# A change to a kernel

A Trainium2 kernel in raw Bass. Each change is traced through the code before it is run; then its result is given, and at the end why.

## The inputs

From the reference program:

~~~python
D_MODEL = 1024
BATCH = 1
SEQ = 256
DEPTH = 2
GRID_W = 64
CTX_LEN = 256
EPS = 1e-6
MLSTM_HEADS = 8
MLSTM_DQK = 64
MLSTM_DV = 64
MLSTM_CONV = 3
MLSTM_CHUNK = 64
DIFF_HEADS = 4
DIFF_DQK = 64
DIFF_DV = 128
ROPE_BASE = 10000.0
Q_BLOCK = 128
CONV_WIDTH = 31
D_FF = 2816
N_EXPERTS = 8
TOP_K = 2
D_FF_EXPERT = 2816
MOE_BLOCK = 128
MQK = MLSTM_HEADS * MLSTM_DQK
MV = MLSTM_HEADS * MLSTM_DV
MG = 4 * MLSTM_HEADS
DQK = DIFF_HEADS * 2 * DIFF_DQK
DVW = DIFF_HEADS * DIFF_DV
OFF_MQ = 0
OFF_MK = OFF_MQ + MQK
OFF_MV = OFF_MK + MQK
OFF_MO = OFF_MV + MV
OFF_MG = OFF_MO + MV
OFF_DQ = OFF_MG + MG
OFF_DK = OFF_DQ + DQK
OFF_DV = OFF_DK + DQK
IN0_WIDTH = OFF_DV + DVW
MIX0_WIDTH = MV + DVW
F32 = jnp.float32
HEAD_DIM = 64
DSA_HEADS = 4
DSA_TOPK = 256
IDX_HEADS = 8
IDX_DIM = 32
FOX_HEADS = 6
NSA_HEADS = 6
NSA_KV_GROUPS = 2
NSA_HPG = NSA_HEADS // NSA_KV_GROUPS
NSA_CMP_LEN = 32
NSA_CMP_STRIDE = 16
NSA_SEL_BLOCK = 64
NSA_SEL_N = 16
NSA_WINDOW = 512
NSA_Q_BLOCK = 64
def setup_inputs(seed=0):
    out = dict(first_inputs(seed))
    for name, value in second_inputs(seed + 1).items():
        if name != "x":
            out[name + "_2"] = value
    return out
def setup_inputs(seed=0):
    import zlib
    import numpy as np
    out = dict(_drawn_inputs(seed))
    spreads = {}
    factors = {'l0_mlstm_norm_g': 3.632,
     'l0_lambda_q2': 2.957,
     'l1_conv_pw1_b': 4.3,
     'l1_conv_dw_b': 3.715,
     'l1_conv_ln_b': 3.53,
     'l1_conv_pw2_b': 3.745,
     'l1_ffn_post_g': 4.037,
     'b_ada_2': 8.0,
     'cmp_pe_2': 8.0,
     'ln_g_2': 3.985,
     'ln_b_2': 3.884}
    for name, (base, spread) in spreads.items():
        noise = np.random.default_rng([zlib.crc32(name.encode()), seed]).standard_normal(out[name].shape)
        drawn = base * np.exp(spread * noise) if base else spread * noise
        out[name] = jnp.asarray(drawn.astype(out[name].dtype))
    for name, factor in factors.items():
        out[name] = (out[name] * factor).astype(out[name].dtype)
    return out
~~~

## The kernel

This version passes the check below. Parts that the changes do not touch are left out, as marked.

~~~python
from contextlib import ExitStack
import math
import numpy as np
import concourse.bass as bass
from concourse import mybir
F32 = mybir.dt.float32
ALU = mybir.AluOpType
ACT = mybir.ActivationFunctionType
AX = mybir.AxisListType.X
P = 128
D = 1024
KT = D // P
T = 256
C = 256
TT = T // P
FF = 2816
FT = FF // P
NE = 8
# ... lines 19 to 24 stand in the diff
LN_EPS = 1e-5
ALPHA = (2.0 * 2) ** 0.25
LAM_INIT = 0.8 - 0.6 * math.exp(-0.3 * 0)
NC = 15
TOPK = 64
CAP = 98
RANK_CAPS = (98, 88, 80, 72, 64, 64, 64)
RANK_ORDER = (0, 6, 1, 2, 5, 3, 4)
HALF = 64
PLACES = [(0, HALF)] + [(1 + r, RANK_CAPS[r]) for r in RANK_ORDER]
FEW = [n == HALF for _c, n in PLACES]
STEPS = sorted(set(RANK_CAPS), reverse=True)
LARGER = [sum(n > step for n in RANK_CAPS) for step in STEPS]
LAYERS = 2
MOD_CH = 6 * D // P // 2
MOD_FIRST = 8
IN0_CH = 15
IN0_UNITS = ("gates", "", "mq0", "mk0", "mq1", "mk1", "mq2", "mk2", "mq3", "mk3", "mv0", "", "mv1", "", "dq0", "dk0", "dv0", "",
             "dq1", "dk1", "om0", "om1", "dq2", "dk2", "dv1", "", "dq3", "dk3", "om2", "om3")
OUT_CH = KT * KT // BLOCKS
FFN_CH = 3 * KT * FT // BLOCKS
PW1_CH = 2 * OUT_CH
ADA_CH = 3 * D // P // 2
EXPERT_CH = FFN_CH
IN2_CH = 17
CMP_CH = 4
L2_CH = IN2_CH + CMP_CH + OUT_CH
L2_UNITS = ("qi0", "qi1", "ki", "kw", "t2", "", "kc", "vc", "t1", "", "c0", "", "ks", "small", "c1", "", "qn0", "qn1", "c2", "", "c3", "",
            "qn2", "sg5", "sg6", "sg7", "t0", "", "qf0", "kf0", "qf1", "kf1", "qf2", "kf2", "sg2", "kd", "sg3", "qd0", "sg4", "qd1",
            "sg0", "sg1")
L2_BESIDE = ("t0", "t1", "", "qf0", "kf0", "", "qf1", "kf1", "", "qf2", "kf2", "sg2", "kd", "sg3", "qd0", "sg4", "qd1", "sg0", "", "sg1",
             "", "", "", "")
PRE_CH = MOD_CH + IN0_CH + OUT_CH + FFN_CH + MOD_CH + LAYERS * ADA_CH + PW1_CH + OUT_CH
STREAM_CH = PRE_CH + NE * EXPERT_CH + LAYERS * L2_CH
HOMES = (6144, 10752, 13104, 15968)
# ... lines 60 to 98 left out
                                   for k in range(TT)], 1)
    t["iota"] = np.broadcast_to(np.arange(CAP)[None, :], (P, CAP))
    t["caps"] = np.broadcast_to(np.array(STEPS + LARGER)[None, :], (P, 2 * len(STEPS)))
    t["one_of"] = np.zeros((P, 63), np.float32)
    t["one_of"][:, 31] = 1.0
    return t
def offsets(widths):
    at, out = 0, {}
    for n, w in widths:
        out[n] = (at, w)
        at += w
    return out, at
CONST_W = [("ones", P), ("ident", P), ("sel", 2), ("rot_ax", P), ("rot64", P), ("rot32", P), ("cos_ax", T), ("sin_ax", T),
           ("cos64", T), ("sin64", T), ("cos32", T), ("sin32", T), ("ncum", TT * T), ("cmask", 3 * P),
           ("fmask", T), ("bmask", T), ("cmpmask", TT * 16), ("iota", CAP), ("sel16", 16), ("one_of", 63), ("caps", 2 * len(STEPS))]
CONST_AT, CONST_N = offsets(CONST_W)
CONST_FIRST = 2 * P + 2
SMALL_W = [("c", 8), ("c_ctx", 8), ("mod_b0", 48), ("pre0", 8), ("post0", 8), ("gate_b", 4), ("conv_w", 24),
           ("mnorm", 4), ("lam", 4), ("dnorm", 4), ("fpre0", 8), ("fpost0", 8), ("mod_b1", 48), ("pre1", 8),
           ("post1", 8), ("pw1_b", 16), ("dw_w", 31 * 8), ("dw_b", 8), ("ln_g", 8), ("ln_b", 8), ("pw2_b", 8),
           ("fpre1", 8), ("fpost1", 8), ("router", 64), ("c2", 8)]
SMALL_AT, SMALL_N = offsets(SMALL_W)
LAYER_W = [("b_ada", 24), ("pe_k", 32), ("pe_v", 32), ("ln_g2", 8), ("ln_b2", 8), ("b_f", 6)]
LAYER_AT, LAYER_N = offsets(LAYER_W)
def interleave(n, m):
    main, side = [], []
    for k in range(n):
        main.append(k + len(side))
        while len(side) < (k + 1) * m // n:
            side.append(k + 1 + len(side))
    return main, side
class Stream:
    def __init__(self, nc, ring, dram, sems, homes, home_sems, home_first):
        self.nc, self.ring, self.dram, self.landed = nc, ring, dram, sems
        self.homes, self.home_landed, self.home_first = homes, home_sems, home_first
        self.used = self.issued = 0
        self.total = 0
        self.base = 0
    def begin(self, base, total):
        self.used = self.issued = 0
        self.total, self.base = total, base
    def home(self, g):
        return g - self.home_first if self.home_first <= g < self.home_first + len(self.homes) else None
    def turn(self, g):
        return g if g < self.home_first else g - len(self.homes)
    def chunk(self, g):
        if self.home(g) is not None:
            return self.homes[self.home(g)]
        slot = self.turn(g) % RING
        return self.ring[:, slot * CH:(slot + 1) * CH]
# ... lines 149 to 155 stand in the diff
        t = self.turn(g) - RING
        return t if t < self.home_first else t + len(self.homes)
    def may_issue(self, g, first, end):
        if g >= self.total:
            return False
        if self.home(g) is not None:
            return first + RING >= self.home_first
        return self.before(g) is None or self.before(g) < end
    def load(self, sp, first, n, freed):
        while self.may_issue(self.issued, first, first + n):
# ... lines 166 to 172 stand in the diff
        clear_together(self.nc, self.landed + self.home_landed)
class Stage:
    left = []
    def __init__(self, nc, name, sems):
        self.nc, self.name, self.names = nc, name, sems
    def __enter__(self):
        self.stack = ExitStack()
        self.sems = {n: self.stack.enter_context(self.nc.semaphore(f"{self.name}_{n}")) for n in self.names}
        Stage.clear_left(self.nc)
        self.inner = ExitStack()
        self.block = self.inner.enter_context(self.nc.Block())
        return self.block, [self.sems[n] for n in self.names]
    def __exit__(self, *a):
        self.inner.close()
        Stage.left.append(self)
    @staticmethod
    def clear_left(nc):
        while Stage.left:
            stage = Stage.left.pop()
            clear_together(nc, list(stage.sems.values()))
            stage.stack.close()
def clear_together(nc, sems):
    numbers = sorted(s.num for s in sems)
    while numbers:
        n = 1
        while n < len(numbers) and numbers[n] == numbers[0] + n:
            n += 1
        nc.gpsimd.sem_clear(range(numbers[0], numbers[0] + n))
        numbers = numbers[n:]
class Chain:
    def __init__(self, eng, sem):
        self.eng, self.sem, self.n = eng, sem, 0
    def __call__(self, ins):
# ... lines 206 to 210 left out
    def sync(self):
        self.eng.wait_ge(self.sem, self.n)
def build(nc, a):
    ctx = ExitStack()
    with ctx:
        def sb(name, n):
            return ctx.enter_context(nc.sbuf_tensor("sb_" + name, [P, n], F32))
        ring = sb("ring", RING * CH)
# ... lines 219 to 223 left out
        XT = sb("XT", KT * T)[:, :].rearrange("p (k t) -> p k t", k=KT)
        U2 = sb("U2", KT * 2 * T)[:, :].rearrange("p (k t) -> p k t", k=KT)
        YT = sb("YT", KT * T)[:, :].rearrange("p (k t) -> p k t", k=KT)
        mod = sb("mod", 48)
        mod1 = sb("mod1", 48)
        modc = sb("modc", 16)
        adac = sb("adac", LAYERS * 24)
        coef = sb("coef", 16)
        cs = sb("cs", 24)
        rstd = sb("rstd", T)
        mean = sb("mean", T)
        lam = sb("lam", 8)
        arena = sb("arena", 18448)
        full_flag = ctx.enter_context(nc.sbuf_tensor("full_flag", [P, 1], mybir.dt.int32))
        expert_at = ctx.enter_context(nc.sbuf_tensor("expert_at", [P, 8], mybir.dt.int32))
        PS = ctx.enter_context(nc.psum_tensor("PS", [P, 8, 512], F32))
        UX = U2[:, :, C:C + T]
        UC = U2[:, :, 0:C]
        def const(name):
            at, w = CONST_AT[name]
            return consts[:, at:at + w]
        def sm(name, i=0, n=None):
            at, w = SMALL_AT[name]
            return small[:, at + i:at + (w if n is None else i + n)]
        layer_now = [0]
        def lsm(name, i=0, n=None):
            at, w = LAYER_AT[name]
            at += LAYER_N * layer_now[-1]
            return all_small[:, at + i:at + (w if n is None else i + n)]
        ones, ident = const("ones"), const("ident")
        def area(at, n):
            return arena[:, at:at + n]
        landed = [ctx.enter_context(nc.semaphore(f"landed{i}")) for i in range(RING)]
        home_landed = [ctx.enter_context(nc.semaphore(f"home_landed{i}")) for i in range(len(HOMES))]
        ws = Stream(nc, ring, a["stream"], landed, [area(at, CH) for at in HOMES], home_landed, PRE_CH - OUT_CH + RING)
        late = ctx.enter_context(nc.semaphore("late_inputs"))
        def bc(ap2, k):
            return ap2.unsqueeze(1).broadcast_to([ap2.shape[0], k, ap2.shape[1]])
        class Side:
            def __init__(self, places, parts, acc_at, buffers):
                self.places, self.parts, self.buffers = places, parts, buffers
                self.vec = [v for n, v, _o, _b in parts for _ in range(n)]
                self.acc = area(acc_at, buffers * 256).rearrange("p (b n) -> p b n", b=buffers)
            def sum_rows(self, dve, link, z, acc_ready, acc_used):
                ws.wait(dve, self.places[z])
                if z >= self.buffers:
                    dve.wait_ge(acc_used[z % 4], (z - self.buffers) // 4 + 1)
                w = ws.chunk(self.places[z]).rearrange("p (n k c) -> p n k c", n=2, k=KT)
                o = self.acc[:, z % self.buffers, :].rearrange("p (n c) -> p n c", n=2)
                vec = self.vec[z]
                link(dve.tensor_scalar(o, w[:, :, 0, :], vec[:, 0:1], None, ALU.mult))
                for kt in range(1, KT):
                    ins = dve.scalar_tensor_tensor(out=o, in0=w[:, :, kt, :], scalar=vec[:, kt:kt + 1], in1=o,
                                                   op0=ALU.mult, op1=ALU.add)
                    if kt < KT - 1:
                        link(ins)
                ins.then_inc(acc_ready, 1)
            def sum_partitions(self, pe, z, acc_ready, acc_used):
                if z % 4 < 3:
                    return
                pe.wait_ge(acc_ready, z + 1)
                row = z // 4
                for g in range(4):
                    pe.matmul(PS[32 * g:32 * g + 32, 7, 0:256], const("one_of")[:, 31 - row:63 - row], self.acc[:, (z - 3 + g) % self.buffers, :],
                              start=(row == 0), stop=(z + 1 == len(self.places)), tile_position=(0, 32 * g)).then_inc(acc_used[g], 1)
            def turn(self, pe, side_copied, side_turned):
                pe.wait_ge(side_copied, 1)
                for h in range(2):
                    ins = pe.transpose(PS[:, 7, 256 + h * P:256 + (h + 1) * P], self.acc[:, 0, h * P:(h + 1) * P], ident)
                ins.then_inc(side_turned, 1)
            def finish(self, dve, acc_used, side_copied, side_turned, side_done):
# ... lines 295 to 298 left out
                rows = PS[:, 7, 256:512].rearrange("p (h g j) -> p j g h", h=2, g=4)
                at = 0
                for n, _v, out, bias in self.parts:
                    ps = rows[:, at // 4:(at + n) // 4, :, :]
                    out, bias = (None if x is None else x.rearrange("p (j g h) -> p j g h", g=4, h=2) for x in (out, bias))
                    ins = dve.tensor_copy(out, ps) if bias is None else dve.tensor_tensor(out, ps, bias, ALU.add)
                    ins.then_inc(side_done, 1)
                    at += n
        class Task:
            def __init__(self, chunk, matmuls, engine, evacuate, needs=(), serial=False, turn=False, after=(), peek=None, columned=None, banks=None):
                self.chunk, self.matmuls, self.engine, self.evacuate = chunk, matmuls, engine, evacuate
                self.needs, self.serial, self.turn, self.count = needs, serial, turn, None
                self.after, self.peek, self.columned = after, peek, columned or {}
                self.banks, self.release, self.steps, self.side_first = banks, None, {}, False
        SUM_BANKS = (0, 1)
        def project(name, n, tasks, side=None, tail=0, stores=()):
            first = ws.used
            nb = 7 if side else 8
            n_side = sum(part[0] for part in side[0]) if side else 0
# ... lines 318 to 323 left out
            for t in tasks:
# ... lines 325 to 328 left out
                if t.matmuls:
# ... lines 330 to 333 left out
                    if t.chunk is not None:
                        last[t.chunk] = len(fills)
                    if t.columned and t.chunk is not None:
# ... lines 337 to 353 left out
            with Stage(nc, name, ["chain_d", "chain_a", "bank_full", "act_done", "dve_done", "acc_ready", "acc_used0", "acc_used1",
# ... lines 355 to 360 left out
                def wait_done(eng, t):
                    eng.wait_ge(by[t.engine], t.count)
                @block.sync
                def _(sp):
                    freed = {main[k]: (by[emptied[k].engine], emptied[k].count) if k in emptied else (bank_full, last[k]) for k in range(n)}
                    freed.update({p: (acc_ready, z + 1) for z, p in enumerate(places)})
                    ws.load(sp, first, n + n_side, [freed[p] for p in range(n + n_side)])
                    for target, source, made in stores:
                        wait_done(sp, made)
                        sp.dma_start(target, source).then_inc(stored, 16)
                    if stores:
                        sp.wait_ge(stored, 16 * len(stores))
                        sp.nop()
                @block.tensor
                def _(pe):
                    z = 0
                    for j, t in enumerate(fills):
                        if j == flush:
# ... lines 379 to 381 left out
                            sd.turn(pe, side_copied, side_turned)
                        if t.chunk is not None:
                            ws.wait(pe, first + main[t.chunk])
# ... lines 385 to 389 left out
                        chunk = None if t.chunk is None else ws.chunk(first + main[t.chunk])
# ... lines 391 to 398 left out
                        else:
                            for i, (o, l, r, s, e) in enumerate(t.matmuls(bank, chunk)):
                                if i in t.steps:
                                    wait_done(pe, t.steps[i])
                                ins = pe.transpose(o, l, r) if t.turn else pe.matmul(o, l, r, start=s, stop=e)
                            ins.then_inc(bank_full, 1)
                        k = t.chunk
                        if k is not None and last[k] == j + 1 and z < k and z < n_side:
# ... lines 407 to 410 left out
                    if n_side and flush is None:
                        sd.turn(pe, side_copied, side_turned)
                def evacuate(eng, who, link):
                    z = 0
                    for t in tasks:
                        if t.engine == who:
                            if t.serial and t.count > 1:
                                eng.wait_ge(by[who], t.count - 1)
                            for other in t.after:
                                wait_done(eng, other)
                            if t.matmuls or t.peek:
                                fill = t if t.matmuls else t.peek
                                eng.wait_ge(bank_full, fill.fill)
                                for column, n_ in t.columned.items():
                                    eng.wait_ge(columns[column], n_)
                                t.evacuate(eng, PS[:, fill.banks[0], :], link).then_inc(by[who], 1)
                            else:
                                if t.side_first:
                                    for z in range(z, n_side):
                                        sd.sum_rows(eng, link, z, acc_ready, acc_used)
                                    z = n_side
                                    sd.finish(eng, acc_used, side_copied, side_turned, side_done)
                                    eng.wait_ge(side_done, len(sd.parts))
                                for need in t.needs:
                                    wait_done(eng, need)
                                t.evacuate(eng, None, link).then_inc(by[who], 1)
                        if who == "dve" and t.matmuls and t.chunk is not None and last[t.chunk] == t.fill and z < n_side:
                            sd.sum_rows(eng, link, z, acc_ready, acc_used)
                            z += 1
                    if who == "dve" and n_side and flush is None:
                        for z in range(z, n_side):
                            sd.sum_rows(eng, link, z, acc_ready, acc_used)
                        sd.finish(eng, acc_used, side_copied, side_turned, side_done)
# ... lines 444 to 474 left out
        def warm(add, func, needs=()):
            at = 6 if func == ACT.Silu else 7
            return add(None, None, "act", lambda act, bank, link: nc.scalar.activation(red[:, at:at + 1], ones[:, 0:1], func), needs)
# ... lines 478 to 482 left out
        def token_rstd(add, total, eps):
            t = add(None, None, "dve", token_sums(1.0 / D, eps, red[:, 0:2]), () if total is None else (total,))
            if total is not None:
# ... lines 486 to 488 left out
        def spread_rows(add, col, made, halves, after=()):
# ... lines 490 to 496 left out
        def squares(add, x, sq, ready):
# ... lines 498 to 502 left out
            rows = add(None, matmuls, "act", lambda act, bank, link: nc.scalar.activation(mean[:, 0:T], bank[:, 0:T], ACT.Copy),
                       columned=dict.fromkeys(range(3)))
            rows.steps = {2 * q: made[q] for q in range(KT // 2)}
            return rows
        def rstd_of_rows(add, rows, eps):
            def matmuls(bank, chunk):
                return [(bank[:, t:t + 1], mean[:, t * P:(t + 1) * P], const("sel16")[:, 0:1], True, True) for t in range(TT)]
            t = add(None, matmuls, "dve", lambda dve, bank, link: dve.tensor_scalar(red[:, 0:2], bank[:, 0:2], 1.0 / D, eps, ALU.mult, ALU.add), (rows,))
            t = add(None, None, "act", lambda act, bank, link: nc.scalar.activation(red[:, 2:4], red[:, 0:2], ACT.Sqrt), (t,))
            return add(None, None, "dve", lambda dve, bank, link: dve.reciprocal(red[:, 2:4], red[:, 2:4]), (t,))
        def add_residual(add, y, rs_made, after=()):
            out = []
            lo, hi = slice(0, KT // 2), slice(KT // 2, KT)
# ... lines 516 to 521 left out
        def modulate(add, total, tmp, weight, shift):
# ... lines 523 to 525 left out
            one, two = spread_rows(add, red[:, 2:4], made, (scale(slice(0, KT // 2)), scale(slice(KT // 2, KT))))
# ... lines 527 to 532 left out
        def center(add, x, sq, total, eps):
            t = add(None, None, "dve", token_sums(-1.0 / D, 0.0, red[:, 4:6]), () if total is None else (total,))
            if total is not None:
# ... lines 536 to 540 left out
            lo, hi = slice(0, KT // 2), slice(KT // 2, KT)
# ... lines 542 to 544 left out
        def pointwise(name, steps, prefetch=False, beside=None):
            with Stage(nc, name, ["step_done", "turned"]) as (block, (step_done, turned)):
                def run(eng, who):
                    own = 0
                    place, other = (beside or {}).get(who, (-1, None))
                    if place == 0:
                        other(eng, turned)
                    for i, (w, f) in enumerate(steps):
                        if w.rstrip("!") == who:
                            own += 1
                            assert w == who or steps[i - 1][0].rstrip("!") == who
                            if i and w == who:
                                eng.wait_ge(step_done, i)
                            f(eng).then_inc(step_done, 1)
                            if own == place:
                                other(eng, turned)
                    eng.nop()
                if prefetch:
                    @block.sync
                    def _(sp):
                        ws.load(sp, ws.used, 0, [])
# ... lines 566 to 589 left out
        def ffn(name, src, side, gate, g):
# ... lines 591 to 593 left out
            first = ws.used
            n2 = KT * FT // BLOCKS
            n_side = sum(part[0] for part in side[0])
# ... lines 597 to 600 left out
            with Stage(nc, name, ["chain", "pair_ready", "silu_ready", "hidden_done", "w2_chunk", "y_ready", "y_done",
# ... lines 602 to 606 left out
                def _(sp):
# ... lines 608 to 610 left out
                    ws.load(sp, first, FFN_CH + n_side, [freed[p] for p in range(FFN_CH + n_side)])
                @block.tensor
                def _(pe):
                    for m in range(FT):
                        ws.wait(pe, first + main[m])
                        if m >= 4:
                            pe.wait_ge(hidden_done, m - 3)
                        w = ws.chunk(first + main[m]).rearrange("p (n k c) -> p n k c", n=2, k=KT)
# ... lines 619 to 630 left out
                    for o in range(KT):
                        if o >= 3:
                            pe.wait_ge(y_done, o - 2)
                        for m in range(FT):
                            if b % BLOCKS == 0:
                                ws.wait(pe, first + main[FT + b // BLOCKS])
                            if o == 0:
                                pe.wait_ge(hidden_done, m + 1)
                            w = ws.chunk(first + main[FT + b // BLOCKS])
# ... lines 640 to 655 left out
                    sd.turn(pe, side_copied, side_turned)
# ... lines 657 to 672 left out
                    dve.tensor_tensor(coef[:, 0:8], gate, g, ALU.mult).then_inc(weights, 1)
                    for m in range(FT):
                        e = EX[:, m % 2, :]
                        dve.wait_ge(silu_ready, m + 1)
                        dve.tensor_tensor(H[:, m, :], PS[:, m % 4, T:2 * T], e, ALU.mult).then_inc(hidden_done, 1)
                        for z in sides_after(m):
                            sd.sum_rows(dve, link, z, acc_ready, acc_used)
                    for k in range(FT, FFN_CH):
                        for z in sides_after(k):
                            sd.sum_rows(dve, link, z, acc_ready, acc_used)
                    sd.finish(dve, acc_used, side_copied, side_turned, side_done)
        ws.begin(0, STREAM_CH)
        cs32 = area(10240, KT * 32).rearrange("p (k v) -> p k v", k=KT)
        rstd2 = area(10496, 2 * T)
        sq2 = area(0, KT * 2 * T).rearrange("p (k t) -> p k t", k=KT)
        xr2 = area(4096, KT * 2 * T).rearrange("p (k t) -> p k t", k=KT)
        part = area(8192, MOD_FIRST * 2 * P).rearrange("p (k n) -> p k n", k=MOD_FIRST)
        lq = sm("lam")
        with Stage(nc, "head", ["small_in", "x_in", "ctx_in", "chain", "zeroed", "vec_ready", "sq_ready", "sum_ready", "var_ready", "std_ready",
                                "lam_mult", "lam_sum", "lam_exp", "q0", "q1", "q2", "q3", "part_copied", "mod_summed", "coef_ready",
                                "scaled", "u_done"]) as (
                block, (small_in, x_in, ctx_in, chain, zeroed, vec_ready, sq_ready, sum_ready, var_ready, std_ready, lam_mult, lam_sum,
                        lam_exp, q0, q1, q2, q3, part_copied, mod_summed, coef_ready, scaled, u_done)):
            quarter = (q0, q1, q2, q3)
            U_ACT = 6
            @block.sync
            def _(sp):
                sp.dma_start(small[:, :], a["small"]).then_inc(small_in, 16)
                sp.dma_start(consts[:, 0:CONST_FIRST], a["consts"][:, 0:CONST_FIRST]).then_inc(small_in, 16)
# ... lines 702 to 708 stand in the diff
                ws.load(sp, 0, MOD_FIRST, [(part_copied, k + 1) for k in range(MOD_FIRST)])
                sp.wait_ge(late, 16 * 2)
                sp.nop()
            @block.gpsimd
            def _(pool):
                pool.memset(cs32, 0.0).then_inc(zeroed, 1)
            @block.scalar
            def _(act):
                act.wait_ge(small_in, 32)
                act.wait_ge(zeroed, 1)
                for v, name in enumerate(("c", "c_ctx")):
                    nc.scalar.activation(cs32[:, :, v], sm(name), ACT.Silu).then_inc(vec_ready, 1)
                nc.scalar.activation(cs[:, 0:8], sm("c"), ACT.Silu)
                act.wait_ge(ctx_in, 16)
                for h in range(2):
                    nc.scalar.activation(sq2[:, 4 * h:4 * h + 4, 0:C], UC[:, 4 * h:4 * h + 4, :], ACT.Square).then_inc(sq_ready, 1)
                act.wait_ge(x_in, 16)
                for h in range(2):
                    nc.scalar.activation(sq2[:, 4 * h:4 * h + 4, C:C + T], XT[:, 4 * h:4 * h + 4, :], ACT.Square).then_inc(sq_ready, 1)
                act.wait_ge(lam_sum, 1)
                nc.scalar.activation(lam[:, 2:4], PS[:, 6, 0:2], ACT.Exp).then_inc(lam_exp, 1)
                act.wait_ge(var_ready, 1)
                nc.scalar.activation(rstd2, rstd2, ACT.Sqrt).then_inc(std_ready, 1)
                for k in range(MOD_FIRST):
                    for q in quarter:
                        act.wait_ge(q, k + 1)
                    nc.scalar.activation(part[:, k, :], PS[:, k % 4, 0:2 * P], ACT.Copy).then_inc(part_copied, 1)
                act.wait_ge(coef_ready, 4)
                act.wait_ge(scaled, KT)
# ... lines 738 to 741 left out
            def _(pe):
# ... lines 743 to 750 left out
                for k in range(MOD_FIRST):
                    ws.wait(pe, k)
                    if k >= 4:
                        pe.wait_ge(part_copied, k - 3)
                    w = ws.chunk(k).rearrange("p (n k c) -> p n k c", n=2, k=KT)
# ... lines 756 to 761 left out
                for k in range(MOD_FIRST):
                    pe.wait_ge(part_copied, k + 1)
                    for h in range(2):
                        n = 2 * k + h
                        ins = pe.matmul(PS[:, 5, 2 * n:2 * n + 2], part[:, k, h * P:(h + 1) * P], const("sel"), start=True, stop=True)
# ... lines 767 to 799 left out
        def mpart(i, m=None):
            return (mod if m is None else m)[:, KT * i:KT * (i + 1)]
# ... lines 802 to 819 left out
        EE = [area(at, 2048).rearrange("p (d s t) -> p d s t", d=2, s=4) for at in EE_AT]
# ... lines 821 to 823 left out
        PB = [area(at, 1024).rearrange("p (b n) -> p b n", b=2) for at in (6176, 7200, SCR + 1024)]
# ... lines 825 to 1000 left out
        def head_out(h):
            def matmuls(bank, chunk):
                out = []
                for d in range(2):
                    for t in range(2):
                        keys = [0, 1] + ([2] if (d, t) == (0, 0) else [3] if (d, t) == (1, 1) else [2, 3])
                        at = (2 * d + t) * 65
                        out += [(c, d == t == 1 and s == keys[-1], bank[c:c + 64, at:at + 65], EE[h % 2][:, d, s, t * P + c:t * P + c + 64], vm[:, s, h, :],
# ... lines 1009 to 1039 left out
        def turn_mixed(m, src, need):
            def matmuls(bank, chunk):
                return [(bank[:, t * P:(t + 1) * P], src(t), ident, True, True) for t in range(2)]
            if m < 4:
                o_turned[m] = add(None, matmuls, "dve", lambda dve, bank, link: dve.tensor_tensor(mixT[:, m, :], bank[:, 0:T], om[:, m, :], ALU.mult),
                                  (need,), turn=True, after=(o_ready[m],))
            else:
                o_turned[m] = add(None, matmuls, "act", lambda act, bank, link: nc.scalar.activation(mixT[:, m, :], bank[:, 0:T], ACT.Copy,
                                                                                                    scale=hg[:, m:m + 1]), (need,), turn=True)
        halves = [slice(0, 64), slice(64, P)]
# ... lines 1050 to 1082 left out
        def turn_probs0(i):
            done["turned", i] = add(None, lambda bank, chunk: [(bank[:, s * P:(s + 1) * P], PB[i % 3][:, 0, s * P:(s + 1) * P], ident, True, True)
                                                               for s in range(4)], "act",
                                    lambda act, bank, link: nc.scalar.activation(PT[:, i % 2, :], bank, ACT.Copy),
                                    (done["differ", i],), turn=True, after=((done["out", i - 2],) if i >= 2 else (n_done[7],)))
# ... lines 1088 to 1130 left out
        for i in range(len(jobs) + 2):
# ... lines 1132 to 1146 left out
            if i == 7:
                diff_norm(slice(0, 3), done["out", 5])
# ... lines 1149 to 1151 left out
        diff_norm(slice(3, 4), done["out", 7])
# ... lines 1153 to 1173 left out
        project("layer0", IN0_CH, tasks, ([(MOD_CH - MOD_FIRST, cs[:, 0:8], mod[:, 2 * MOD_FIRST:2 * MOD_CH],
                                            sm("mod_b0")[:, 2 * MOD_FIRST:2 * MOD_CH])], SCR, 4), tail=OUT_CH)
# ... lines 1176 to 1195 left out
        def taps(seq, needs):
            def f(dve, b, link):
                at = {}
                for z, (k, w) in enumerate(seq):
                    x, y = hp[:, k, w:w + T], YT[:, k, :]
                    if k in at:
                        dve.wait_ge(link.sem, at[k])
# ... lines 1203 to 1206 left out
                    if z < len(seq) - 1:
                        link.go(ins)
                        at[k] = link.n
# ... lines 1210 to 1231 left out
        for x, y in zip(first_tiles[AHEAD:] + [None] * AHEAD, second_tiles):
            order += [y] if x is None else [y, x]
# ... lines 1234 to 1291 left out
        project("pw2", OUT_CH, tasks)
# ... lines 1293 to 1391 left out
        with Stage(nc, "experts", ["s1_built", "sg_built", "left_done", "right_done", "silu_ready", "hidden", "sg_turned", "pl_copied",
# ... lines 1393 to 1397 left out
            first = ws.used
            first_place = ws.base + first
# ... lines 1400 to 1402 left out
            chunks_at = [sum(FT if FEW[i] else COUNTED for i in range(e)) for e in range(NE + 1)]
            turns_at = [KT * sum(not FEW[i] for i in range(e)) for e in range(NE + 1)]
            pairs_at = [FT // 2 * sum(FEW[:e]) for e in range(NE + 1)]
            def over_capacity(eng):
                return eng.value_load(full_flag[0:1, 0:1], min_val=0, max_val=1)
            @block.sync
            def _(sp):
                while ws.may_issue(ws.issued, first, last_ch):
                    g, old = ws.issued, ws.before(ws.issued)
                    if old is not None and old >= first:
                        old -= first
                        e, k = divmod(old, EXPERT_CH)
                        if k < (FT if FEW[e] else COUNTED):
                            sp.wait_ge(left_done, chunks_at[e] + k + 1)
                            sp.wait_ge(right_done, chunks_at[e] + k + 1)
                        elif FEW[e]:
                            tiles = 2 * min(KT // 2, ((k - FT + 1) * BLOCKS - 1) // (2 * FT) + 1)
                            sp.wait_ge(y_left, e * KT + tiles)
                            sp.wait_ge(y_right, e * KT + tiles)
                        else:
                            sp.wait_ge(y_left, (e + 1) * KT)
                            sp.wait_ge(y_right, (e + 1) * KT)
                    e, k = divmod(g - first, EXPERT_CH)
                    if not 1 <= e < NE:
                        source = ws.dram[g]
                    else:
                        if e == 1 and k == 0:
                            sp.wait_ge(ranked, 1)
                        if k == 0:
# ... lines 1432 to 1438 stand in the diff
            def _(pe):
                def hidden_tile(e, m, src, n):
                    w = ws.chunk(first + e * EXPERT_CH + m).rearrange("p (n k c) -> p n k c", n=2, k=KT)
                    for h in range(2):
                        for kt in range(KT):
                            for c, side_done, _y, _g in sides:
                                ins = pe.matmul(PS[c:c + 64, m % 4, h * T:h * T + n], w[:, h, kt, c:c + 64], src[:, kt, 0:n],
                                                start=(kt == 0), stop=(kt == KT - 1))
                                if h == 1 and kt == KT - 1:
                                    ins.then_inc(side_done, 1)
                def down(e, o, n):
                    for m in range(FT):
                        b = o * FT + m
                        g = first + e * EXPERT_CH + FT + b // BLOCKS
                        if b % BLOCKS == 0 or m == 0:
                            ws.wait(pe, g)
                        if o == 0 and m >= FT - 3:
                            pe.wait_ge(hidden, e * FT + m + 1)
                        w = ws.chunk(g)[:, (b % BLOCKS) * P:(b % BLOCKS + 1) * P]
                        for c, side_done, y_done, _g in sides:
                            ins = pe.matmul(PS[c:c + 64, 4 + o % 2, 0:n], w[:, c:c + 64], H[:, m, 0:n],
                                            start=(m == 0), stop=(m == FT - 1))
                            if m == FT - 1:
                                ins.then_inc(y_done, 1)
                            elif b % BLOCKS == BLOCKS - 1 and not FEW[e]:
                                ins.then_inc(side_done, 1)
                def hidden_pair(e, j):
                    ws_ = [ws.chunk(first + e * EXPERT_CH + 2 * j + z).rearrange("p (n k c) -> p n k c", n=2, k=KT) for z in range(2)]
                    for kt in range(KT):
# ... lines 1468 to 1477 left out
                def down_pair(e, q):
                    for m in range(FT):
# ... lines 1480 to 1483 left out
                        for z, (c, _d, y_done, _g) in enumerate(sides):
                            b = (2 * q + z) * FT + m
                            g = first + e * EXPERT_CH + FT + b // BLOCKS
                            if m == 0 or b % BLOCKS == 0:
                                ws.wait(pe, g)
                            ins = pe.matmul(PS[c:c + HALF, 4 + q % 2, 0:P], H[:, m // 2, HALF * (m % 2):HALF * (m % 2 + 1)],
                                            ws.chunk(g)[:, (b % BLOCKS) * P:(b % BLOCKS + 1) * P], start=(m == 0), stop=(m == FT - 1))
                            if m == FT - 1:
                                ins.then_inc(y_done, 2)
                def place_pair(e, q):
# ... lines 1494 to 1498 left out
                    for z in range(2):
                        rows = slice(HALF * z, HALF * (z + 1))
                        ins = pe.matmul(PS[:, 2 + z, 0:T], YC[rows, q % 2, :], PL[rows, :], start=True, stop=True)
# ... lines 1502 to 1513 left out
                def few_rows(e):
                    for j in range(FT // 2):
                        for z in range(2):
                            ws.wait(pe, first + e * EXPERT_CH + 2 * j + z)
# ... lines 1518 to 1550 left out
                def turn(e, o):
                    n = PLACES[e][1]
                    pe.wait_ge(y_copied, turns_at[e] + o + 1)
                    if o >= 2:
                        pe.wait_ge(yc_copied, e * KT + o - 1)
                    pe.transpose(PS[0:n, o % 2, 0:P], YF[:, o % 2, 0:n], ident).then_inc(turned, 1)
# ... lines 1557 to 1564 left out
                def within_capacity():
# ... lines 1566 to 1568 left out
                    for e in range(NE):
# ... lines 1570 to 1573 left out
                        for m in range(FT):
                            ws.wait(pe, first + e * EXPERT_CH + m)
# ... lines 1576 to 1586 left out
                        for o in range(KT):
# ... lines 1588 to 1592 left out
                            if o >= 1:
                                turn(e, o - 1)
# ... lines 1595 to 1602 left out
                        turn(e, KT - 1)
                        place(e, KT - 2)
                    place_last(NE - 1)
                def over():
                    for e in range(NE):
                        for m in range(FT):
                            ws.wait(pe, first + e * EXPERT_CH + m)
# ... lines 1610 to 1707 left out
            def _(dve):
# ... lines 1709 to 1723 left out
                def one_hot(e, dst, which, built):
                    n = PLACES[e][1]
                    twice = FEW[e] and built is sg_built
# ... lines 1727 to 1841 left out
        for ly in range(LAYERS):
# ... lines 1843 to 1891 left out
            rows = [(0, 0, P), (1, P, 2 * P)]
            def index_head(t, h, *needs):
                _t, at_, n_ = rows[t]
# ... lines 1895 to 1916 left out
            def search(t, step):
                _t, at_, n_ = rows[t]
# ... lines 1919 to 1944 left out
            def span(t):
                return slice(0, P) if t == 0 else slice(P, 3 * P)
            def keys(t):
                return slice(0, P * (t + 1))
            def vals(c0, t):
                return [tokm[:, s, c0:c0 + 64] for s in range(t + 1)]
            halves = [slice(0, 64), slice(64, P)]
# ... lines 1952 to 2005 left out
            def softmax_scale(i, job):
                S_ = ST[:, i % 3, :]
                def f(dve, b, link):
# ... lines 2009 to 2011 left out
                    if job["coef"] is not None:
# ... lines 2013 to 2021 left out
            def pieces(job):
                out = []
                for base, brs in job["outs"]:
                    for bi, vs in brs:
                        for z, v in enumerate(vs):
                            out.append((base, bi, z * P, v.shape[0], v, len(out) * P))
                return out
            def turn_probs(i, job):
                ps = pieces(job)
                for lo in range(0, len(ps), 4):
                    part = ps[lo:lo + 4]
                    def matmuls(bank, chunk, part=part, lo=lo):
                        return [(bank[0:rows_, at_ - lo * P:at_ - lo * P + P],
                                 buffer(PBW[i % 3], PBC[:, i % 3, :], job, bi)[:, k0:k0 + rows_], ident, True, True)
                                for _b, bi, k0, rows_, _v, at_ in part]
                    def f(act, bank, link, part=part, lo=lo):
                        z = 0
                        while z < len(part):
                            e = z + 1
                            while e < len(part) and part[e][3] == part[z][3]:
                                e += 1
                            rows_, at_ = part[z][3], part[z][5]
                            ins = nc.scalar.activation(PT[0:rows_, i % 2, at_:at_ + P * (e - z)],
                                                       bank[0:rows_, at_ - lo * P:at_ - lo * P + P * (e - z)], ACT.Copy)
                            if e < len(part):
# ... lines 2047 to 2051 left out
                    done["turned", i] = add(None, matmuls, "act", f, needs, turn=True)
            def weigh_values(i, job):
# ... lines 2054 to 2056 left out
                def matmuls(bank, chunk):
                    return [(bank[base:base + v.shape[1], 0:P], v, PT[0:rows_, i % 2, at_:at_ + P],
                             z == 0 or ps[z - 1][0] != base, z == len(ps) - 1 or ps[z + 1][0] != base)
                            for z, (base, bi, k0, rows_, v, at_) in enumerate(ps)]
# ... lines 2061 to 2242 left out
        ws.clear()
        clear_together(nc, [late])
# ... lines 2245 to 2251 left out
def to_chunks(b):
    return b.reshape(-1, BLOCKS, P, P).transpose(0, 2, 1, 3).reshape(-1, P, CH)
# ... lines 2254 to 2274 left out
def layer_chunks(w_in, cmp_w1, cmp_w2, w_out):
    at, s = 0, {}
    for name, w in (("dsa_q", 256), ("dsa_k", 64), ("dsa_v", 64), ("idx_q", 256), ("idx_k", 32), ("idx_w", 8),
                    ("fox_q", 384), ("fox_k", 384), ("fox_v", 384), ("fox_f", 6), ("nsa_q", 384), ("kc", 128),
                    ("vc", 128), ("ks", 128), ("vs", 128), ("kw", 128), ("vw", 128), ("nsa_g", 18), ("gate", 1024)):
        s[name] = w_in[:, at:at + w]
        at += w
# ... lines 2282 to 2296 left out
def lay_out(i):
# ... lines 2298 to 2306 left out
    for m in range(4):
        cut.update({n + str(m): w[:, at + P * m:at + P * (m + 1)] for n, w, at in (("mq", win, 0), ("mk", win, 512), ("om", win, 1536),
                                                                                 ("dq", diff, 0), ("dk", diff, 512))})
    for m in range(2):
        cut.update({n + str(m): w[:, at + 2 * P * m:at + 2 * P * (m + 1)] for n, w, at in (("mv", win, 1024), ("dv", diff, 1024))})
# ... lines 2312 to 2323 left out
    stream = np.concatenate(parts, 0)
    def rows(m):
# ... lines 2326 to 2333 left out
    sm = {
# ... lines 2335 to 2338 left out
        "lam": rows(np.stack([i["l0_lambda_q1"], i["l0_lambda_q2"], i["l0_lambda_k1"], i["l0_lambda_k2"]], 1)),
# ... lines 2340 to 2357 left out
    return {"stream": stream, "small": np.ascontiguousarray(small), "layer_small": np.ascontiguousarray(np.concatenate(layer, 1)),
            "consts": const, "xT": feature_major(i["x"]), "ctxT": feature_major(i["ctx"])}
# ... lines 2360 to 2370 left out
~~~

## The check

Each version is built for the chip and then run in the instruction-level simulator with its race detector on. The run must end, and the outputs must be finite and agree with the reference within bounds. A version can fail by a data race, a semaphore race, a deadlock, NaN or inf, wrong values, a read of memory that it has not written, or a refusal by the build. The simulator fills memory that was never written with NaN and refuses most reads of bytes that still belong to an earlier tile.

## Change 1, to the kernel above

~~~diff
--- before.py
+++ after.py
@@ -19,6 +19,7 @@
 BLOCKS = 16
 CH = BLOCKS * P
 RING = 9
+UNDER_WAY = 3
 NEG = -1e30
 FLOOR = -1e20
 EPS = 1e-6
@@ -149,7 +150,16 @@
     def landing(self, g):
         return self.landed[self.turn(g) % RING] if self.home(g) is None else self.home_landed[self.home(g)]
     def wait(self, eng, g):
-        eng.wait_ge(self.landing(g), 16 if self.home(g) is not None else 16 * (self.turn(g) // RING + 1))
+        self.wait_part(eng, g, 1)
+    def wait_part(self, eng, g, part):
+        turns = 0 if self.home(g) is not None else self.turn(g) // RING
+        eng.wait_ge(self.landing(g), 16 * (2 * turns + part + 1))
+    def send(self, sp, g, source, under_way=None):
+        for part in range(2):
+            if under_way is not None:
+                self.wait_part(sp, *divmod(2 * g + part - under_way, 2))
+            rows = slice(part * (P // 2), (part + 1) * (P // 2))
+            sp.dma_start(self.chunk(g)[rows, :], source[rows, :]).then_inc(self.landing(g), 16)
     def before(self, g):
         if self.home(g) is not None or self.turn(g) < RING:
             return None
@@ -166,7 +176,7 @@
             g, old = self.issued, self.before(self.issued)
             if old is not None and old >= first:
                 sp.wait_ge(*freed[old - first])
-            sp.dma_start(self.chunk(g), self.dram[self.base + g]).then_inc(self.landing(g), 16)
+            self.send(sp, g, self.dram[self.base + g])
             self.issued += 1
         self.used = first + n
     def clear(self):
@@ -702,7 +712,7 @@
                 sp.dma_start(UC, a["ctxT"]).then_inc(ctx_in, 16)
                 sp.dma_start(XT, a["xT"]).then_inc(x_in, 16)
                 for g in range(MOD_FIRST):
-                    sp.dma_start(ws.chunk(g), ws.dram[g]).then_inc(landed[g % RING], 16)
+                    ws.send(sp, g, ws.dram[g])
                 sp.dma_start(consts[:, CONST_FIRST:], a["consts"][:, CONST_FIRST:]).then_inc(late, 16)
                 sp.dma_start(all_small[:, :], a["layer_small"]).then_inc(late, 16)
                 ws.issued = MOD_FIRST
@@ -1432,7 +1442,7 @@
                             column = PLACES[e][0] - 1
                             at = sp.value_load(expert_at[0:1, column:column + 1], min_val=EXPERT_CH, max_val=(NE - 1) * EXPERT_CH)
                         source = ws.dram[bass.ds(at + (first_place + k), 1)].rearrange("a p n -> (a p) n")
-                    sp.dma_start(ws.chunk(g), source).then_inc(ws.landing(g), 16)
+                    ws.send(sp, g, source, UNDER_WAY)
                     ws.issued += 1
                 ws.used = last_ch
             @block.tensor
~~~

### Trace

1. The diff, hunk by hunk.
 - The constant `UNDER_WAY = 3` is added.
 - `wait` becomes `wait_part(eng, g, 1)`. `wait_part` waits on `landing(g)` for `16 * (2 * turns + part + 1)`. A new `send` issues two DMAs per chunk, partitions 0-63 and 64-127, each adding 16 to `landing(g)`, with an optional throttle wait before each.
 - `load` calls `send` with no throttle.
 - The head stage's first eight chunks go through `send` with no throttle.
 - The experts stage calls `ws.send(sp, g, source, UNDER_WAY)`.

2. Full waits, by the numbers. `CH = 2048` and `RING = 9`. Chunk 0 has turn 0: both halves add 16, giving 32, and `wait` asks `16 * (0 + 1 + 1) = 32`. Chunk 9, same slot, has `turns = 1`: the total is 64 and the wait asks 64. A home chunk has `turns = 0`, so the wait asks 32, where its `home_landed` semaphore gets 32. The old value for a home was 16, for one DMA. Every full wait asks for the sum of everything issued so far on that semaphore, so no partial mix meets it.

3. Does a slot's next turn add to the semaphore while an older wait is pending? In `load`, `sp.wait_ge(*freed[old - first])` precedes the reload, and the consumer that frees the slot has itself passed the full wait. In the experts stage `left_done`/`right_done` or `y_left`/`y_right` stand before the reload in the same way. Those consumers are PE instructions behind `ws.wait`. Nothing of a new turn starts before the old turn reached its full count, so full waits stay exact.

4. The head stage. The old code incremented `landed[g % RING]` for g = 0..7. `landing(g)` gives `landed[turn(g) % RING]`, and `turn(g) = g` below `home_first`, so the semaphores are the same. `PRE_CH` is 24 + 15 + 4 + 33 + 24 + 24 + 8 + 4 = 136, so `home_first` is 136 - 4 + 9 = 141, and chunks 0..7 are ring chunks. The PE reads through `ws.wait(pe, k)`, which asks 32. This closes.

5. Operands. Destination `self.chunk(g)[rows, :]` is a [64, 2048] slice starting at partition 0 or 64; the source rows match. In the experts stage the dynamic source is rearranged to `"(a p) n"` with a = 1, 128 rows, so slicing 0:64 and 64:128 stays inside. Dim 0 is the partition dim with 64 rows, which a DMA may take. The two halves cover 128 rows with no overlap, so the bytes equal the old single load. `ring` and `HOMES` keep their sizes; no space is added.

6. Semaphore range. `STREAM_CH` = 136 + 8 * 33 + 2 * 25 = 450 chunks; less 4 homes over 9 slots is about 50 turns, so the largest count is near 1600 against 800 before. The Trainium skill does not give a semaphore's largest value; nothing printed shows this to be too much.

7. The throttle, by hand. `divmod(2 * g + part - 3, 2)` for part 0 is `(g - 2, 1)`, and for part 1 is `(g - 1, 0)`. With g = 200: before half 0, SP waits for chunk 198 in full; before half 1, it waits for chunk 199's half 0. Can this hang? Both targets were issued earlier on SP's own stream or by an earlier stage, and DMAs complete without anything from SP. Homes 141..144 have their own semaphores and are indexed through the same functions. No cycle.

8. The wait on `(g - 1, 0)` more closely. Take chunk 199: `turn(199) = 195`, slot 195 % 9 = 6, `turns = 195 // 9 = 21`. `send` for 199 issued half 0 (`.then_inc(self.landing(g), 16)`) and then half 1 on the same `landed[6]`. Before them the semaphore stood at 16 * 42 = 672. Then `send` for 200 issues half 0 and waits `16 * (2 * 21 + 0 + 1) = 688`. At that moment both halves of 199 have been issued and either may be in flight.

9. Does anything order half 0's increments of 199 before half 1's? Between them SP waits only for chunk 198's half 0 (`divmod(2*199 + 1 - 3, 2) = (198, 0)`), not for 199's half 0. They are on one issuing queue, but the Trainium skill's DMA page says completion is not FIFO per issuing engine and that two in-flight DMAs sharing one semaphore can fill each other's count: engine completions of the second can bring it to the first's threshold. So 688 can be met by 16 increments of half 0, by half 1's, or by a mixture.

10. Is the later half perhaps held until 688 was reached otherwise? Half 1 of 199 was issued before the wait in `send(200)`, with nothing in between but chunk 200's own `freed` waits, possible register loads and the `(198, 1)` wait. None of these names 199. The wait is on an intermediate value with two unordered increments outstanding, at every throttled chunk whose predecessor was sent this way.

11. Does that harm data? The throttle wait guards no read: PE reads stand behind the full waits of step 2. So no wrong value or data race follows; what remains is the ambiguous wait itself. The `(g - 2, 1)` wait asks the full total and is exact.

12. Other uses. `load` and the head pass `under_way=None`, so no partial wait is made there. Only the experts stage calls `wait_part` with part 0. `ws.clear()` comes at the end, after the consumers' full waits; the SP throttle waits lie in the earlier experts stage, which closes its block first.

13. Weighing. Coverage, counts, slots, homes and hang all close. The surviving fault is the wait on `(g - 1, 0)`: two DMAs on one semaphore, both in flight, and a threshold that either can meet. It occurs on every schedule in the experts stage, and the race detector is expected to report it as a semaphore race. The remaining doubt is whether the detector treats DMAs of one queue as completing in order.

Verdict before the run: it fails with a semaphore race (chance of passing: 17 in 100).

### Result

The version failed with a semaphore race.

~~~text
SemaphoreRace: SP (I-6498) waits for semaphore $100 landed0 >= 528, which can be met by SP (I-6023) (incremented it to 528) and also by SP (I-6024) (incremented it to 544): on hardware the wait may pass after either.
~~~

## Trying a fix

Steps 8 to 10 found it. Here `send(149)` waits for `(148, 0)`: turn 144, slot 0, 16 turns, so `landed0 >= 528`; I-6023 and I-6024 are chunk 148's halves. Each half needs its own semaphore, which keeps three halves under way.

~~~diff
--- before.py
+++ after.py
@@ -148,11 +148,14 @@
         slot = self.turn(g) % RING
         return self.ring[:, slot * CH:(slot + 1) * CH]
-    def landing(self, g):
-        return self.landed[self.turn(g) % RING] if self.home(g) is None else self.home_landed[self.home(g)]
+    def landing(self, g, part):
+        if self.home(g) is None:
+            return self.landed[2 * (self.turn(g) % RING) + part]
+        return self.home_landed[2 * self.home(g) + part]
     def wait(self, eng, g):
-        self.wait_part(eng, g, 1)
+        for part in range(2):
+            self.wait_part(eng, g, part)
     def wait_part(self, eng, g, part):
         turns = 0 if self.home(g) is not None else self.turn(g) // RING
-        eng.wait_ge(self.landing(g), 16 * (2 * turns + part + 1))
+        eng.wait_ge(self.landing(g, part), 16 * (turns + 1))
     def send(self, sp, g, source, under_way=None):
         for part in range(2):
@@ -160,5 +163,5 @@
                 self.wait_part(sp, *divmod(2 * g + part - under_way, 2))
             rows = slice(part * (P // 2), (part + 1) * (P // 2))
-            sp.dma_start(self.chunk(g)[rows, :], source[rows, :]).then_inc(self.landing(g), 16)
+            sp.dma_start(self.chunk(g)[rows, :], source[rows, :]).then_inc(self.landing(g, part), 16)
     def before(self, g):
         if self.home(g) is not None or self.turn(g) < RING:
@@ -264,6 +267,6 @@
         def area(at, n):
             return arena[:, at:at + n]
-        landed = [ctx.enter_context(nc.semaphore(f"landed{i}")) for i in range(RING)]
-        home_landed = [ctx.enter_context(nc.semaphore(f"home_landed{i}")) for i in range(len(HOMES))]
+        landed = [ctx.enter_context(nc.semaphore(f"landed{i}")) for i in range(2 * RING)]
+        home_landed = [ctx.enter_context(nc.semaphore(f"home_landed{i}")) for i in range(2 * len(HOMES))]
         ws = Stream(nc, ring, a["stream"], landed, [area(at, CH) for at in HOMES], home_landed, PRE_CH - OUT_CH + RING)
         late = ctx.enter_context(nc.semaphore("late_inputs"))
~~~

Each semaphore now has one DMA per turn, and its next increment follows the freeing of the slot, after the consumer waited for both halves; 528 becomes 272 on a semaphore that only half 0 raises. Thirteen more semaphores are needed, and `clear` covers them through the same lists. Risks are the semaphore total beside two stages' sets and a left-out line that indexes `landed` directly; both look small. Chance of passing: 88 in 100.

The patched version passed the check.

The run confirms that one semaphore per half clears the race; it was not run on a chip. The patch cures the fault: the wait for `(g - 1, 0)` now counts one DMA per turn, and three halves may still be under way. It takes thirteen more semaphores. "Each half needs its own semaphore" holds only for keeping three; waiting for `(g - 1, 1)` before the second half, on the shared semaphore, would also be exact and would leave two under way once that half is sent. No printed place is left to mend.

## Why change 1 failed

The rule: for a wait for at least a count of DMA increments, an increment that it did not count is safe only when ordered after the wait or after the increments that it counted. The second half's increment was ordered after neither. The Trainium skill's page "DMA: Bandwidth & Descriptors" says that a wait can pass early when two DMAs in flight share its semaphore.

Before the change a chunk was one DMA, and every wait asked for all that its semaphore had been sent.

On a chip the wait could pass early, but it only limits loads under way. Readers of the chunk wait for both halves, so the code shows no wrong data (not run).

The trace in hindsight. Steps 8 to 10 decided it, and their numbers for chunk 199 (672, 688) recount correctly.

Step 3 is too wide in "Those consumers are PE instructions behind `ws.wait`" if that covers `load`. Under `load` some chunks are read by the Vector engine: `sum_rows` does `ws.wait(dve, self.places[z])` and frees them through `acc_ready`. The full wait is the same, so the closure stands. Step 10 misnames the waits before chunk 200: `freed` belongs to `load`, while the experts stage waits on `left_done` and `right_done` or `y_left` and `y_right`; none of these names chunk 199 either.

Step 13's open doubt, whether one queue's DMAs count as completing in order, is settled: the checker does not assume it.

To carry over. When a load is split into several DMAs that add to one semaphore, check each wait for less than the full sum: an increment that it does not count must be ordered after the wait or after the increments that it counts, and issue on one queue does not give that order.
